# A change to a kernel

A Trainium2 kernel in raw Bass for eight cores. Each change is traced through the code before it is run; then its result is given, and at the end why.

## The inputs

From the reference program:

~~~python
D_MODEL = 1024
BATCH = 4
SEQ = 4096
DEPTH = 1
MEM_LEN = 256
FOX_HEAD_DIM = 64
FOX_WIDTH = D_MODEL // 2
FOX_HEADS = FOX_WIDTH // FOX_HEAD_DIM
HGRN_KDIM = 128
HGRN_VDIM = 128
HGRN_WIDTH = D_MODEL - FOX_WIDTH
HGRN_HEADS = HGRN_WIDTH // HGRN_VDIM
IN_COLS = 3 * FOX_WIDTH + FOX_HEADS + 4 * HGRN_WIDTH
XATTN_HEADS = 4
XATTN_HEAD_DIM = D_MODEL // XATTN_HEADS
D_FF = 2816
CONV_WIDTH = 3
Q_BLOCK = 128
HGRN_CHUNK = 64
LN_EPS = 1e-5
RMS_EPS = 1e-6
ALPHA = (2.0 * DEPTH) ** 0.25
BETA = (8.0 * DEPTH) ** -0.25
def setup_inputs(seed: int = 0) -> dict:
    key = jax.random.key(seed)
    ks = jax.random.split(key, 24)
    f32 = jnp.float32
    nrm = lambda k, shp, s: jax.random.normal(k, shp, f32) * s
    d_is = D_MODEL ** -0.5
    col_scale = jnp.concatenate([
        jnp.ones((2 * FOX_WIDTH,), f32), jnp.full((FOX_WIDTH,), BETA, f32),
        jnp.ones((FOX_HEADS + 2 * HGRN_WIDTH,), f32), jnp.full((HGRN_WIDTH,), BETA, f32),
        jnp.ones((HGRN_WIDTH,), f32)])
    kv_scale = jnp.concatenate([jnp.ones((D_MODEL,), f32), jnp.full((D_MODEL,), BETA, f32)])
    return {
        'x': nrm(ks[0], (BATCH, SEQ, D_MODEL), 1.0),
        'mem': nrm(ks[1], (BATCH, MEM_LEN, D_MODEL), 1.0),
        'w_in': nrm(ks[2], (DEPTH, D_MODEL, IN_COLS), d_is) * col_scale,
        'b_fox_f': jax.random.uniform(ks[3], (DEPTH, FOX_HEADS), f32, 1.0, 4.0),
        'hgrn_lb_logits': nrm(ks[4], (DEPTH + 1, HGRN_WIDTH), 0.5),
        'hgrn_norm_g': 1.0 + nrm(ks[5], (DEPTH, HGRN_WIDTH), 0.02),
        'w_out': nrm(ks[6], (DEPTH, D_MODEL, D_MODEL), d_is * BETA),
        'ln1_g': 1.0 + nrm(ks[7], (DEPTH, D_MODEL), 0.02),
        'ln1_b': nrm(ks[8], (DEPTH, D_MODEL), 0.02),
        'xa_wq': nrm(ks[9], (DEPTH, D_MODEL, D_MODEL), d_is),
        'xa_wkv': nrm(ks[10], (DEPTH, D_MODEL, 2 * D_MODEL), d_is) * kv_scale,
        'xa_wo': nrm(ks[11], (DEPTH, D_MODEL, D_MODEL), d_is * BETA),
        'ln2_g': 1.0 + nrm(ks[12], (DEPTH, D_MODEL), 0.02),
        'ln2_b': nrm(ks[13], (DEPTH, D_MODEL), 0.02),
        'ffn_w_up': nrm(ks[14], (DEPTH, D_MODEL, 2 * D_FF), d_is),
        'ffn_conv_w': nrm(ks[15], (DEPTH, CONV_WIDTH, 2 * D_FF), CONV_WIDTH ** -0.5),
        'ffn_conv_b': nrm(ks[16], (DEPTH, 2 * D_FF), 0.02),
        'ffn_w_down': nrm(ks[17], (DEPTH, D_FF, D_MODEL), D_FF ** -0.5 * BETA),
        'ln3_g': 1.0 + nrm(ks[18], (DEPTH, D_MODEL), 0.02),
        'ln3_b': nrm(ks[19], (DEPTH, D_MODEL), 0.02),
    }
~~~

## The kernel

This version passes the check below. Parts that the changes do not touch are left out, as marked.

~~~python
from contextlib import ExitStack
import numpy as np
import concourse.bass as bass
import concourse.mybir as mybir
from concourse.bass_utils import run_bass_kernel_spmd
F32 = mybir.dt.float32
BF16 = mybir.dt.bfloat16
AF = mybir.ActivationFunctionType
ALU = mybir.AluOpType
D = 1024
NCH = 8
TCTX = 4096
SEG = 514
TP = 4 * SEG
# ... lines 15 to 33 left out
class Signal:
    def __init__(self, sem, by, start, of):
        self.sem, self.by, self.start, self.of = sem, by, start, of
        self.n, self.at, self.known = start, {}, False
    def __call__(self, *event):
        self.n += self.by
        self.at[event] = self.n
        return self.sem, self.by
    def past(self, *event):
        return self.sem, (self.at[event] if self.known else 1)
# ... lines 44 to 49 left out
        before = self.left.get(i)
# ... lines 51 to 69 left out
def build_program():
    nc = bass.Bass("TRN2", target_bir_lowering=False)
    dt_in = lambda n, sh: nc.dram_tensor(n, sh, F32, kind="ExternalInput").ap()
    xP = dt_in("xP", [8, 128, NCH * 512])
    xhP = dt_in("xhP", [128, NCH * 8])
    xn_d = dt_in("xn", [2056, D])
    lnp = dt_in("lnp", [6, D])
    memP = dt_in("memP", [128, NCH * 256])
    wslab = dt_in("wslab", [68, 128, D])
    w_outP = dt_in("w_outP", [128, NCH * D])
    woP = dt_in("woP", [128, NCH * D])
# ... lines 81 to 87 left out
    w_down = dt_in("w_down", [DFF, D])
    out = nc.dram_tensor("out", [2048, D], F32, kind="ExternalOutput").ap()
    x2s = nc.dram_tensor("x2s", [2048, D], F32).ap()
    with ExitStack() as es:
        uid = [0]
        def T(n, sh, dt, stack=es):
            uid[0] += 1
            return stack.enter_context(nc.sbuf_tensor("sb%d_%s" % (uid[0], n), sh, dt))
# ... lines 96 to 110 left out
        ps = [es.enter_context(nc.psum_tensor("ps%d" % i, [128, 512], F32)) for i in range(8)]
        pb = [p.bitcast(BF16) for p in ps]
# ... lines 113 to 121 left out
        BASE = nc.sbuf_base - NCH * TP * 2
        TOP = nc.sbuf_usable_end // 64 * 64
        SLOT = 2064 * 2
        W = nc.alloc_sbuf_tensor_at("W", [128, NCH, D], BF16, offset=TOP - 5 * SLOT)
        KmT = nc.alloc_sbuf_tensor_at("KmT", [128, NCH, 256], BF16, offset=TOP - SLOT)
        Vm = nc.alloc_sbuf_tensor_at("Vm", [128, 2, D], BF16, offset=BASE + NCH * TP * 2)
        def mix():
            with ExitStack() as es_m:
                def at(n, sh, dt, offset):
                    uid[0] += 1
                    return nc.alloc_sbuf_tensor_at("at%d_%s" % (uid[0], n), sh, dt, offset=(offset + 31) // 32 * 32)
# ... lines 133 to 135 left out
                xb = [at("xb%d" % i, [128, NCH, 512], BF16, TOP - 5 * SLOT + 8192 * i) for i in range(2)]
                cs = [at("cs%d" % i, [96, 512], F32, BASE + 3 * TP * 2 + 2048 * i) for i in range(2)]
                spt = at("spt", [96, 512], F32, BASE + 7 * TP * 2)
                rest = at("rest", [96, 512], F32, BASE + 7 * TP * 2 + 2048)
                F = [at("F%d" % i, [96, 512], BF16, BASE + 6 * TP * 2 + 1024 * i) for i in range(2)]
                G = at("G", [96, 512], BF16, BASE + 6 * TP * 2 + 2048)
# ... lines 142 to 146 left out
                QT = [M("QT%d" % i, [128, 512], BF16) for i in range(2)]
                Qh = [M("Qh%d" % i, [128, 8], BF16) for i in range(2)]
                wff = M("wff", [128, NCH, 96], BF16)
                sel = M("sel", [96, 1024], BF16)
                hmask = M("hmask", [128, 28, 8], F32)
# ... lines 152 to 157 stand in the diff
                cqh = M("cqh", [128, 8, 8], F32)
                Bk = [M("Bk%d" % i, [128, 8 * i + 8, 8], F32) for i in range(4)]
                wq = [M("wq%d" % i, [128, 4, 8], F32) for i in range(4)]
                Mh = M("Mh", [128, 2, 28, 8], F32)
                Ph = M("Ph", [128, 2, 28, 8], BF16)
# ... lines 163 to 189 left out
                free = [KT[0][:], V1[0][:].rearrange("p k x n -> p (k x n)"), flat(WA[0])[:, 2048:], flat(WB[0])[:, 2048:]]
                memb = flat(WB[0])[:, 0:2048].rearrange("p (c n) -> p c n", n=256)
                mslab = [f[:, 1024 * i:1024 * i + 1024] for f, m in zip(free, (4, 4, 1, 2)) for i in range(m)]
                assert nc.sbuf_base <= TOP - 5 * SLOT, nc.sbuf_base - TOP + 5 * SLOT
# ... lines 194 to 204 stand in the diff
                po_s = signals("cst_in x_in0 x_in1 xh_in wa_in0 wa_in1 wb_in0 wb_in1 wff_in sel_in w_out_in "
                               "m_in0 m_in1 m_in2 m_in3 m_in4 m_in5 m_in6 m_in7", "pool")
                cst_in, x_in, xh_in, wa_in, wb_in, wff_in, sel_in, w_out_in = (po_s[0], po_s[1:3], po_s[3], po_s[4:6], po_s[6:8], po_s[8],
                                                                               po_s[9], po_s[10])
# ... lines 209 to 212 left out
                def n_steps(n):
                    return 8 * (n % 4) + 8
                STEPS = [(n, s) for n in range(16) for s in range(n_steps(n))]
                FIRST = {n: t for t, (n, s) in reversed(list(enumerate(STEPS)))}
# ... lines 217 to 219 left out
                plan, bank_of, busy = {}, {}, {6: [], 7: []}
                def do(t, *phase):
                    plan.setdefault(t, []).append(phase)
                def fill(t, hold, *phase):
                    while True:
                        free = [b for b in busy if all(t + hold <= t0 or t >= t1 for t0, t1 in busy[b])]
                        if free:
                            b = min(free, key=lambda b: max([t1 for t0, t1 in busy[b] if t1 <= t], default=-100))
                            busy[b].append((t, t + hold))
                            bank_of[phase] = b
                            do(t, *phase)
# ... lines 231 to 233 left out
                for n in range(16):
# ... lines 235 to 240 left out
                    todo += [("turn", a), ("gate", b)] if p == 0 else []
                    todo += [("k", n, 1), ("vi", n, 1, 0), ("vi", n, 1, 1), ("q", n)] + ([("f", n, 0)] if n == 1 else []) + [("f", n, 1)]
                    todo += [("turn", b)] if p == 0 else []
# ... lines 244 to 246 left out
                    for i, ph in enumerate(todo):
                        t = max(t, begin + i * length // len(todo))
                        if ph[0] == "f" and n:
                            t = max(t, f_end[n - 1] + 11)
                        if ph[0] == "turn":
                            t = max(t, gates_at[ph[1]] + (5 if ph[1] % 2 else 4))
                        t = fill(t, 1, *ph)
                        do(t + 1, ph[0] + "_d", *ph[1:])
                        drain[ph] = t + 1
                        if ph[0] == "gate":
                            gates_at[ph[1]] = t
                            do(t + 2, "scan", ph[1])
                            do(t + 3, "split", ph[1])
                            if ph[1] % 2:
                                do(t + 4, "own", ph[1])
                        elif ph == ("turn", b):
                            do(t + 2, "wq", j)
                        elif ph == ("f", n, 0):
                            f0_at = t
                        elif ph == ("f", n, 1):
                            f_at = t + 1
                        elif ph == ("g", n):
                            do(t + 2, "lg", n)
                            lg_at[n] = t + 2
                            if n < 15:
                                do(f0_at + 1, "load", n + 1, 0)
                                do(t + 1, "load", n + 1, 1)
                            else:
                                do(t + 9, "load_w")
                            if j == 0 and p < 3:
                                do(t + 14, "load_p", p + 1)
                    bundle_end = t + 1
                    if n:
                        assert bundle_end <= FIRST[n] + 1, (n, bundle_end, FIRST[n])
                    f_end[n] = f_at
                on = {}
                def put(t, *phase):
                    on[phase] = t
                    do(t, *phase)
# ... lines 286 to 288 left out
                for n in range(16):
                    t = f_end[n]
                    for i, ph in enumerate(("s1", "s2", "s3", "s4")):
                        t = put(behind(t + 1, "kd", n - 1) if ph == "s4" else t + 1, ph, n)
                    put(t + 1, "kf", n)
                    t = put(behind(t + 1, "e_pos", n - 1), "sum", n)
                    put(behind(t + 1, "st_d", n - 2, 2), "ends", n)
# ... lines 296 to 306 left out
                    x = put(behind(x + 1, "st_o", n - 1, 2), "T_d", n)
# ... lines 308 to 311 left out
                    for i in range(3):
                        x = fill(x, 1, "st", n, i)
                        on["st", n, i] = x
                        put(x, "st_o", n, i)
                        put(behind(x + 1, "sb", n - 1, i), "st_d", n, i)
                        assert on["st_d", n, i] == x + 1
# ... lines 318 to 327 left out
                    t = put(behind(t + 1, "mixed", n - 1), "o_d", n)
                    assert t == on["o", n] + 1
                    t = put(behind(t + 1, "ss", n - 1), "square", n)
                    t = fill(t + 1, 1, "ss", n)
                    on["ss", n] = t
                    t = put(behind(t + 1, "gain", n - 1), "ss_d", n)
                    t = put(t + 1, "comb", n)
# ... lines 335 to 340 stand in the diff
                    assert drain["f", n, 0] > max(on["kd", n - 1], on["ktl", n - 1]), (n, drain["f", n, 0], on["kd", n - 1], on["ktl", n - 1])
                    assert drain["qr", n] > on["qe", n - 1], (n, drain["qr", n], on["qe", n - 1])
                    if n > 1:
                        assert drain["vi", n, 0, 0] > max(on["o", n - 2], on["ho", n - 2])
                        assert drain["g", n] > on["mixed", n - 2] and lg_at[n] > on["comb", n - 2]
                    assert on["comb", n] > lg_at[n] and on["qt", n] > drain["qr", n], n
                for p in range(4):
                    t = FIRST[4 * p + 3] + 6
                    do(t - 2, "mh", p)
                    t = fill(t, 1, "hs", p)
                    do(t, "hs_o", p)
                    do(t + 1, "hs_d", p)
                    do(t + 2, "hx", p)
                    t = fill(t + 4, 1, "hv", p)
                    do(t + 1, "hv_d", p)
                    t = fill(t + 2, 1, "ht", p)
                    do(t + 1, "ht_d", p)
                for k in range(3):
                    do(FIRST[13] + 4 + 8 * k, "load_m", (0, 4, 8)[k], (4, 8, 11)[k])
                t = FIRST[15]
                for k in range(8):
                    t = fill(t, 1, "m", k)
                    do(t + 1, "m_d", k)
                    if k < 3:
                        do(t + 1, "load_m", 11 + 2 * k, min(13 + 2 * k, 16))
                    t += 2
# ... lines 367 to 374 stand in the diff
                left = {}
                def take(e, phase, drained, *event):
                    b = bank_of[phase]
                    before = left.get(b)
                    left[b] = (drained, event)
                    if before:
                        e.wait_ge(*before[0].past(*before[1]))
                    return ps[b]
                def go(e, phases, t):
                    for ph in plan.get(t, ()):
                        if ph[0] in phases:
                            phases[ph[0]](e, *ph[1:])
# ... lines 387 to 398 left out
                def pool_load_m(e, first, end):
                    if first == 0:
                        e.wait_ge(*g_ps.past(11))
                        e.wait_ge(*pv.past(FIRST[12] - 1, 1))
                        e.wait_ge(*hv_ps.past(2))
                        e.dma_start(out=memb.rearrange("p c n -> p (c n)"), in_=memP).then_inc(*m_in[0]("mem"))
                    for n in range(first, end):
                        if n >= 11 and n % 2:
                            e.wait_ge(*m_ps.past((n - 11) // 2))
# ... lines 408 to 436 left out
                def pool_states(e, n, k):
                    a, b = ((1, 5), (5, 9), (9, 10))[k]
                    e.wait_ge(*state.past(n, (3, 7, 8)[k]))
                    if k == 0 and n:
                        e.wait_ge(*o_ps.past(n - 1))
                        e.wait_ge(*ho_ps.past(n - 1))
                    e.tensor_copy(out=Sbf[:, a:b, :], in_=Sal[:, a:b, :]).then_inc(*state_b(n, k))
                def pool_mixed(e, n):
                    p, j = n // 4, n % 4
                    e.wait_ge(*gained.past(n))
                    e.tensor_tensor(out=A[:, 4 + p, SEG * j + 2:SEG * j + SEG], in0=osb[:], in1=gf[n % 2][:],
                                    op=ALU.mult).then_inc(*mixed(n))
                def pool(e):
# ... lines 450 to 459 left out
                    phases = {"load": pool_load, "load_p": pool_load_p, "load_m": pool_load_m, "load_w": pool_load_w, "mh": pool_mh, "kf": pool_keys,
                              "kd": pool_keys_decayed, "sb": pool_states, "mixed": pool_mixed}
# ... lines 462 to 464 left out
                def pe_scores(e, t):
# ... lines 466 to 483 left out
                    for x in range(2):
                        r = slice(64 * x, 64 * x + 64)
                        mm = e.matmul(ps[i[x]][:, 0:512 - off], KT[p % 2][r, 128 * kt:128 * kt + 128], QT[n % 2][r, off:512], start=True,
# ... lines 487 to 489 left out
                    if diag:
                        for x in range(2):
                            h = 2 * p + x
                            e.matmul(ps[i[x]][:, 0:512 - off], sel[:, 128 * h:128 * h + 128], F2[j][:, off:512], start=False, stop=False)
                            e.matmul(ps[i[x]][:, 0:128], ident, cst[:, C_TRI:C_TRI + 128], start=False, stop=True).then_inc(*s_ps(t, x))
                def pe_values(e, t):
                    n, s = STEPS[t]
                    p, j = n // 4, n % 4
                    kt, off, diag = step(n, s)
                    first = 8 * j + 4
# ... lines 500 to 506 stand in the diff
                        e.wait_ge(*p_exp.past(t, x))
                        if s == first:
                            e.wait_ge(*scaled.past(n, x))
                        for q in range(off // 128, 4):
                            mm = e.matmul(ps[4 + x][:, 65 * q:65 * q + 65], PT[(2 * t + x) % NPT][:, 128 * q - off:128 * q - off + 128],
                                          V1[p % 2][:, kt, x, :], start=(s == 0), stop=(s == first - 1 or kt == first + q),
                                          skip_group_check=True)
                        mm.then_inc(*pv(t, x))
# ... lines 515 to 522 left out
                def pe_decays_turned(e, b):
                    take(e, ("turn", b), ckd, *(("q", b) if b % 2 == 0 else (b,)))
                    pt = pb[bank_of["turn", b]]
# ... lines 526 to 578 left out
                def pe_halo_projections(e, p):
                    pt = take(e, ("hp", p), hp_sb, p)
# ... lines 581 to 586 left out
                    mm.then_inc(*hp_ps(p))
                def pe_out_turned(e, n):
                    take(e, ("ot", n), ot_sb, n)
                    pt = pb[bank_of["ot", n]]
                    e.wait_ge(*normed.past(n, 1))
# ... lines 592 to 594 left out
                def pe_halo_scores(e, p):
                    take(e, ("hs", p), sh_d, p)
                    e.wait_ge(*hp_sb.past(p))
# ... lines 598 to 646 left out
                def pe_sums(e, n, k):
                    take(e, ("st", n, k), *((state, n, 4 * k + 3) if k < 2 else (hsd, n)))
# ... lines 649 to 661 left out
                def pe_halo_out(e, n):
                    pt = take(e, ("ho", n), hfin, "o", n)
                    e.wait_ge(*hsd.past(n))
                    e.wait_ge(*state_b.past(n, 0))
                    e.wait_ge(*qtd.past("e", n))
                    e.matmul(pt[:, 0:2], vt[n % 2][64:128, 3, :], sth[64:128, :], start=True, stop=False)
                    e.matmul(pt[:, 0:2], Sbf[:, 1, :], qe[:, 0:2], start=False, stop=True).then_inc(*ho_ps(n))
                def pe_out(e, n):
                    pt = take(e, ("o", n), o_sb, n)
                    e.wait_ge(*scd.past(n))
                    e.wait_ge(*state_b.past(n, 2))
# ... lines 673 to 679 left out
                    mm.then_inc(*o_ps(n))
                def pe_squares(e, n):
                    pt = take(e, ("ss", n), ssl, n)
                    e.wait_ge(*o_sq.past(n))
                    e.matmul(pt[:, :], ones_v[:], osq[:]).then_inc(*ss_ps(n))
                def pe_memory(e, k):
                    pt = take(e, ("m", k), m_sb, k)
# ... lines 687 to 698 left out
                    mm.then_inc(*m_ps(k))
                def pe_final(e):
                    e.wait_ge(*hfin.past("q"))
                    e.matmul(ps[0][:, 0:32], ones_v[:], ohq[:].rearrange("p h q -> p (h q)")).then_inc(*ss_ps("h"))
                def pe(e):
                    left.clear()
                    phases = {"gate": pe_gate, "turn": pe_decays_turned, "k": pe_key, "vi": pe_value, "f": pe_forget, "q": pe_query,
                              "qr": pe_query_r, "g": pe_out_gate, "hp": pe_halo_projections, "ot": pe_out_turned, "hs": pe_halo_scores,
                              "hs_o": pe_halo_scores_odd, "hv": pe_halo_values, "ht": pe_halo_turned, "T": pe_keys_turned,
                              "sc": pe_chunk_scores, "st": pe_sums, "st_o": pe_sums_odd, "ho": pe_halo_out, "o": pe_out,
# ... lines 709 to 715 left out
                def act_exps(e, t):
# ... lines 717 to 721 left out
                    for x in range(2):
                        no = 2 * t + x
                        if no >= NPT:
                            e.wait_ge(*pv.past((no - NPT) // 2, (no - NPT) % 2))
                        e.wait_ge(*s_ps.past(t, x))
                        e.activation(out=PT[no % NPT][:, 0:512 - off], in_=ps[sring.of.get((t, x), 0)][:, 0:512 - off], func=AF.Exp,
# ... lines 728 to 756 left out
                def act_ends(e, n):
                    e.wait_ge(*cumd.past(n))
                    if n >= 2:
                        e.wait_ge(*state.past(n - 2, 9))
# ... lines 761 to 774 left out
                def act_out_gate(e, n):
                    e.wait_ge(*g_sb.past(n))
                    if n >= 2:
                        e.wait_ge(*comb.past(n - 2))
# ... lines 779 to 786 left out
                def act_square(e, n):
                    e.wait_ge(*o_sb.past(n))
                    if n:
                        e.wait_ge(*ss_ps.past(n - 1))
                    e.activation(out=osq[:], in_=osb[:], func=AF.Square).then_inc(*o_sq(n))
                def act_scale(e, n):
                    e.wait_ge(*ss_ps.past(n))
                    if n:
                        e.wait_ge(*gained.past(n - 1))
                    e.activation(out=lm[:], in_=bank("ss", n)[:, :], func=AF.Ln, bias=RMS_EPS).then_inc(*ssl(n))
                def act_scaled(e, n):
                    e.wait_ge(*comb.past(n))
                    e.activation(out=lm[:], in_=lm[:], func=AF.Exp).then_inc(*eu(n))
# ... lines 800 to 804 left out
                def act_final(e):
                    e.wait_ge(*hp_sb.past(3))
                    e.activation(out=lh[:], in_=gh[:], func=AF.Exp, scale=-1.0).then_inc(*hfin_a("e"))
                    e.wait_ge(*hfin_a.past("e"))
                    e.activation(out=lh[:], in_=lh[:], func=AF.Ln, bias=1.0).then_inc(*hfin_a("lg"))
                    e.wait_ge(*ss_ps.past("h"))
                    e.activation(out=qh[:].rearrange("p h q -> p (h q)"), in_=ps[0][:, 0:32], func=AF.Ln, bias=RMS_EPS).then_inc(*hfin_a("l"))
                    e.wait_ge(*comb.past("h"))
                    e.activation(out=qh[:], in_=qh[:], func=AF.Exp).then_inc(*eu("h"))
                def act(e):
                    e.wait_ge(*pp_in.past())
                    e.activation(out=lbt[:, 8:16], in_=pp[:, PP_LBL:PP_LBL + 8], func=AF.Exp).then_inc(*lbexp())
                    phases = {"gate_d": act_gate, "wq": act_wq, "s1": act_s1, "s2": act_s2, "s3": act_s3, "s4": act_s4, "ends": act_ends,
                              "tail_e": act_tail, "e_neg": act_neg, "e_pos": act_pos, "lg": act_out_gate, "T_d": act_keys_turned,
                              "square": act_square, "ss_d": act_scale, "eu": act_scaled, "hx": act_halo, "fin": act_final}
# ... lines 820 to 861 left out
                def dve_decays_turned(e, b):
                    pt = pb[bank_of["turn", b]]
# ... lines 864 to 889 left out
                def dve_key(e, n, k):
                    p, j = n // 4, n % 4
                    if p >= 2 and j == 0 and k == 0:
                        e.wait_ge(*s_ps.past(FIRST[4 * p - 4] - 1, 1))
# ... lines 894 to 897 left out
                def dve_value(e, n, k, half):
                    p, j = n // 4, n % 4
                    if p >= 2 and j == 0 and k == 0 and half == 0:
                        e.wait_ge(*pv.past(FIRST[4 * p - 4] - 1, 1))
                        e.wait_ge(*hv_ps.past(p - 2))
                    if n >= 2 and k == 0 and half == 0:
                        e.wait_ge(*o_ps.past(n - 2))
                        e.wait_ge(*ho_ps.past(n - 2))
# ... lines 906 to 911 left out
                def dve_query(e, n):
                    if n >= 2:
                        e.wait_ge(*s_ps.past(FIRST[n - 1] - 1, 1))
# ... lines 915 to 928 left out
                def dve_out_gate(e, n):
                    e.wait_ge(*g_ps.past(n))
                    if n >= 2:
                        e.wait_ge(*mixed.past(n - 2))
                    e.tensor_scalar(out=gf[n % 2][:], in0=bank("g", n)[:, :], scalar1=-80.0, scalar2=None, op0=ALU.max).then_inc(*g_sb(n))
                def dve_halo_projections(e, p):
                    pt = bank("hp", p)
                    e.wait_ge(*hp_ps.past(p))
# ... lines 937 to 940 left out
                    e.tensor_scalar(out=gh[:, p, :], in0=pt[:, 16:24], scalar1=-80.0, scalar2=None, op0=ALU.max).then_inc(*hp_sb(p))
# ... lines 942 to 968 left out
                def dve_qt(e, n):
# ... lines 970 to 972 left out
                    e.wait_ge(*hp_sb.past(p))
# ... lines 974 to 978 left out
                def dve_qe(e, n):
                    p, j = n // 4, n % 4
                    e.wait_ge(*e_cum.past(n))
                    if n:
                        e.wait_ge(*o_ps.past(n - 1))
                        e.wait_ge(*ho_ps.past(n - 1))
                    e.tensor_tensor(out=qe[:, 0:2], in0=qh[:, p, 2 * j:2 * j + 2], in1=Ec[:, 0:2], op=ALU.mult)
                    e.tensor_tensor(out=qe[:, 2:514], in0=qr[:], in1=Ec[:, 2:514], op=ALU.mult).then_inc(*qtd("e", n))
                def dve_chunk_scores(e, n):
                    e.wait_ge(*sc_ps.past(n))
                    if n:
                        e.wait_ge(*o_ps.past(n - 1))
# ... lines 991 to 993 left out
                def dve_states(e, n, k):
# ... lines 995 to 997 left out
                    if n:
                        e.wait_ge(*state_b.past(n - 1, k))
                    for s in ((0, 1, 2, 3), (4, 5, 6, 7), (8, 9))[k]:
                        sums = bank("st", n, k)[:, 128 * (s % 4):128 * (s % 4) + 128]
                        dst = S0[:] if s == 9 else Sal[:, s + 1, :]
                        if s:
                            e.wait_ge(*state.past(n, s - 1))
                        elif n % 4:
                            e.wait_ge(*state.past(n - 1, 9))
                        else:
                            e.tensor_copy(out=dst, in_=sums).then_inc(*state(n, 0))
                            continue
                        e.scalar_tensor_tensor(out=dst, in0=Sal[:, s, :] if s else S0[:], scalar=el[n % 2][:, s:s + 1], in1=sums,
                                               op0=ALU.mult, op1=ALU.add).then_inc(*state(n, s))
                    if k == 2:
                        if n:
                            e.wait_ge(*ho_ps.past(n - 1))
                        e.tensor_tensor(out=sth[64:128, :], in0=bank("st", n, 2)[64:128, 256:258], in1=cst[64:128, C_HH:C_HH + 2],
                                        op=ALU.mult).then_inc(*hsd(n))
                def dve_halo_out(e, n):
                    p, j = n // 4, n % 4
                    e.wait_ge(*ho_ps.past(n))
                    e.tensor_copy(out=oh[:, p, 2 * j:2 * j + 2], in_=bank("ho", n)[:, 0:2]).then_inc(*hfin("o", n))
                def dve_out(e, n):
                    e.wait_ge(*o_ps.past(n))
                    if n:
                        e.wait_ge(*mixed.past(n - 1))
                    e.tensor_copy(out=osb[:], in_=bank("o", n)[:, :]).then_inc(*o_sb(n))
                def dve_combine(e, n):
                    e.wait_ge(*ssl.past(n))
                    e.wait_ge(*lgd.past(n))
                    e.scalar_tensor_tensor(out=lm[:], in0=lm[:], scalar=-0.5, in1=lg[n % 2][:], op0=ALU.mult,
                                           op1=ALU.subtract).then_inc(*comb(n))
                def dve_gain(e, n):
                    h = n // 4
                    e.wait_ge(*eu.past(n))
                    e.wait_ge(*o_sq.past(n))
                    e.scalar_tensor_tensor(out=osb[:], in0=osb[:], scalar=pp[:, PP_NG + h:PP_NG + h + 1], in1=lm[:], op0=ALU.mult,
                                           op1=ALU.mult).then_inc(*gained(n))
                def dve_scale(e, n):
                    p, j = n // 4, n % 4
                    for x in range(2):
                        if p == 0 and x == 0:
                            e.wait_ge(*wqd.past(j))
                        e.wait_ge(*pv.past(FIRST[n] + 8 * j + 3, x))
# ... lines 1043 to 1057 stand in the diff
                        e.tensor_tensor(out=On[n % 2][:, :, 64 * x:64 * x + 64], in0=o[:, :, 0:64],
                                        in1=rc[x][:].unsqueeze(2).broadcast_to([128, 4, 64]), op=ALU.mult).then_inc(*normed(n, x))
                def dve_out_turned(e, n):
                    p, j = n // 4, n % 4
                    e.wait_ge(*ot_ps.past(n))
                    e.tensor_copy(out=A[:, p, SEG * j + 2:SEG * j + SEG], in_=pb[bank_of["ot", n]][:, 0:512]).then_inc(*ot_sb(n))
                def dve_halo_scores(e, p):
# ... lines 1065 to 1083 left out
                def dve_memory(e, k):
                    e.wait_ge(*m_ps.past(k))
                    if k < 4:
                        e.tensor_copy(out=KmT[:, 2 * k:2 * k + 2, :],
                                      in_=bank("m", k)[:, :].rearrange("p (i n) -> p i n", i=2)).then_inc(*m_sb(k))
                    else:
                        e.tensor_copy(out=Vm[:, :, 256 * (k - 4):256 * (k - 3)],
                                      in_=bank("m", k)[:, :].rearrange("p (m n) -> p m n", m=2)).then_inc(*m_sb(k))
                def dve_final(e):
                    e.wait_ge(*hfin.past("o", 15))
                    e.tensor_tensor(out=ohq[:], in0=oh[:], in1=oh[:], op=ALU.mult).then_inc(*hfin("q"))
                    e.wait_ge(*hfin_a.past("l"))
                    e.wait_ge(*hfin_a.past("lg"))
                    e.scalar_tensor_tensor(out=qh[:], in0=qh[:], scalar=-0.5, in1=lh[:], op0=ALU.mult, op1=ALU.subtract).then_inc(*comb("h"))
                    e.tensor_tensor(out=oh[:], in0=oh[:], in1=gh[:], op=ALU.mult).then_inc(*hfin("g"))
                    e.wait_ge(*eu.past("h"))
                    e.wait_ge(*hfin.past("g"))
# ... lines 1101 to 1103 left out
                    d.then_inc(*hfin("A"))
                def dve(e):
# ... lines 1106 to 1121 left out
                    e.tensor_scalar(out=lbt[:, 4:8], in0=lbt[:, 0:4], scalar1=-1.0, scalar2=1.0, op0=ALU.mult,
                                    op1=ALU.add).then_inc(*misc("oml"))
                    e.wait_ge(*misc.past("oml"))
                    e.tensor_scalar(out=lbt[:, 8:12], in0=lbt[:, 4:8], scalar1=-1.0, scalar2=None, op0=ALU.mult).then_inc(*misc("noml"))
                    phases = {"scan": dve_cumulate, "split": dve_gate_split, "own": dve_own, "turn_d": dve_decays_turned, "k_d": dve_key,
# ... lines 1127 to 1140 stand in the diff
                stage(sg + sp_s + po_s, [sring, ring], pe, act, dve, pool, sp)
        def post(A, W):
            QB5 = [(411 * b, 411 if b < 4 else TP - 411 * 4) for b in range(5)]
            NT = 17
            def rows(t):
# ... lines 1146 to 1150 left out
            def outs(j):
                return min(411, TP - 2 - 411 * j)
            def at(n, sh, dt, offset):
                uid[0] += 1
                return nc.alloc_sbuf_tensor_at("at%d_%s" % (uid[0], n), sh, dt, offset=offset)
# ... lines 1156 to 1162 stand in the diff
            yo = [at("yo%d" % i, [128, D], F32, o_x + 4096 * (3 + i)) for i in range(2)]
            xo = [at("xo%d" % i, [128, D], F32, o_x + 4096 * (5 + i)) for i in range(2)]
            o_r = o_x + 32896
            xin = [at("xin%d" % i, [128, D], F32, o_r + 4096 * i) for i in range(2)]
            y = [at("y%d" % i, [128, D], F32, o_r + 8192 + 4096 * i) for i in range(2)]
            xb = [at("xb%d" % i, [128, D], BF16, o_r + 16384 + 2048 * i) for i in range(2)]
            QX = at("QX", [128, 2, TP], BF16, o_r)
            PX = at("PX", [128, 2, TP], BF16, o_r + 8224)
            rd = [at("rd%d" % i, [128, 412], F32, o_r + 16448 + 1664 * i) for i in range(2)]
            TA = [at("TA%d" % i, [128, 412], F32, o_r + (3328 * i if i < 2 else 8192)) for i in range(3)]
            TG = [at("TG%d" % i, [128, 412], F32, o_r + (3328 * i if i < 2 else 8192) + 1664) for i in range(3)]
            o_w = o_r + 20480
            WU = [at("WU%d" % i, [128, NCH, 128], BF16, o_w + 2048 * i) for i in range(4)]
            gb = at("gb", [128, 2, D], F32, o_w + 8192)
            junk = at("junk", [128, D], BF16, o_w + 16384)
            st = [at("st%d" % i, [128, 8], F32, o_w + 18432 + 32 * i) for i in range(2)]
            assert o_w + 18496 <= o_h
            ident = cst[:, C_ID:C_ID + 128]
            turned = [pb[6], pb[7]]
            sg = signals("y_ps res nmean gmul xn stat cast t_ps xt q_ps q_sb s_ps p_exp d_ps d_inv o_ps o_sb "
                         "u_ps tap conv1 conv0 silu gated")
            (y_ps, res, nmean, gmul, xn, stat, cast, t_ps, xt, q_ps, q_sb, s_ps, p_exp, d_ps, d_inv, o_ps, o_sb,
             u_ps, tap, conv1, conv0, silu, gated) = sg
            sp_s = signals("x_in0 x_in1 x2_out0 x2_out1 x2_out2 x2_out3 gb_in xo_in0 xo_in1 xo_in2 out0 out1", "sp")
            x_in, x2_out, gb_in, x2_in, out_s = sp_s[0:2], sp_s[2:6], sp_s[6], sp_s[7:10], sp_s[10:12]
            po_s = signals("wo_in slab0 slab1 slab2 slab3 wd_in", "pool")
            wo_in, slab_in, wd_in = po_s[0], po_s[1:5], po_s[5]
            ring = Ring([0, 1, 2, 3, 4, 5])
            q_order = [(dc, b) for dc in range(2) for b in range(4)] + [(0, 4), (1, 4)]
            def wait_slab_used(e, n):
                if n < 24:
                    e.wait_ge(*q_ps.past((n - 16) // 2, n % 2, 4))
# ... lines 1195 to 1206 stand in the diff
                    r0, n = rows(t)
                    if t > 4:
                        e.wait_ge(*x2_out[t % 4].past(t - 4))
                    e.wait_ge(*xn.past(1, t))
                    e.dma_start(out=x2s[r0 - 8:r0 - 8 + n, :], in_=X1[t][:]).then_inc(*x2_out[t % 4](t))
                e.dma_start(out=gb[:], in_=lnp[4:6, :].partition_broadcast(128)).then_inc(*gb_in(2))
# ... lines 1213 to 1261 left out
            def pe_rows(e, ln, t, nk, src, wgt):
                for half in range(2):
# ... lines 1264 to 1267 left out
                    for c in range(nk):
# ... lines 1269 to 1273 left out
                        mm = e.matmul(ps[i][0:n, :], lhsT, wgt[:, c, half * 512:(half + 1) * 512],
# ... lines 1275 to 1284 left out
            def pe_q(e, h, dc, b):
# ... lines 1286 to 1293 left out
                for c in range(NCH):
                    mm = e.matmul(ps[i][:, 0:w], WU[n % 4][:, c, :], XT[:, c, c0:c0 + w], start=(c == 0), stop=(c == NCH - 1))
                mm.then_inc(*q_ps(h, dc, b))
            def pe_scores(e, h):
                for b, (c0, w) in enumerate(QB5):
                    e.wait_ge(*q_sb.past(h, 1, b))
                    for mt in range(2):
# ... lines 1301 to 1303 left out
                        for dc in range(2):
                            mm = e.matmul(ps[i][:, 0:w], KmT[:, 2 * h + dc, mt * 128:(mt + 1) * 128], QX[:, dc, c0:c0 + w],
                                          start=(dc == 0), stop=(dc == 1))
                        mm.then_inc(*s_ps(h, mt, b))
            def pe_values(e, h):
                for b, (c0, w) in enumerate(QB5):
# ... lines 1310 to 1313 left out
                    for mt in range(2):
                        mm = e.matmul(ps[i][:, 0:w], ones_1[:], PX[:, mt, c0:c0 + w], start=(mt == 0), stop=(mt == 1))
                    mm.then_inc(*d_ps(h, b))
                    for dv in range(2):
                        i, before = ring.next(o_sb, h, b, dv, tag="o")
                        if before:
                            e.wait_ge(*before[0].past(*before[1]))
                        for mt in range(2):
                            mm = e.matmul(ps[i][:, 0:w], Vm[:, mt, (2 * h + dv) * 128:(2 * h + dv + 1) * 128],
                                          PX[:, mt, c0:c0 + w], start=(mt == 0), stop=(mt == 1))
                        mm.then_inc(*o_ps(h, b, dv))
            def pe_up(e, i, j):
# ... lines 1326 to 1328 left out
                for br in range(2):
# ... lines 1330 to 1335 left out
                    for c in range(NCH):
                        mm = e.matmul(ps[k][:, 0:w], WU[n % 4][:, c, :], XT[:, c, 411 * j:411 * j + w], start=(c == 0),
                                      stop=(c == NCH - 1))
                    mm.then_inc(*u_ps(i, j, br))
            def pe(e):
# ... lines 1341 to 1359 left out
                for t in range(NT):
                    if t:
                        e.wait_ge(*o_sb.past(3, min(4, (cols(t).stop - 1) // 411), 1))
                    else:
                        e.wait_ge(*o_sb.past("halo"))
# ... lines 1365 to 1378 left out
            def act_stat(e, ln, t):
# ... lines 1380 to 1388 left out
                e.activation(out=s[0:n, 4:5], in_=s[0:n, 3:4], func=AF.Ln, bias=LN_EPS, scale=1.0 / D).then_inc(*stat("ln", ln, t))
# ... lines 1390 to 1421 left out
            def act_scores(e, h):
                for b, (c0, w) in enumerate(QB5):
                    for mt in range(2):
                        e.wait_ge(*s_ps.past(h, mt, b))
                        if h:
                            e.wait_ge(*o_ps.past(h - 1, b, 1))
                        e.activation(out=PX[:, mt, c0:c0 + w], in_=ps[ring.of.get(("s", h, mt, b), 0)][:, 0:w], func=AF.Exp,
                                     scale=1.0 / 16.0).then_inc(*p_exp(h, mt, b))
            def act_denominators(e, h):
                for b, (c0, w) in enumerate(QB5):
                    k = 5 * h + b
                    e.wait_ge(*d_ps.past(h, b))
                    if k >= 2:
                        e.wait_ge(*o_sb.past((k - 2) // 5, (k - 2) % 5, 1))
                    e.activation(out=rd[k % 2][:, 0:w], in_=ps[ring.of.get(("d", "ln", h, b), 0)][:, 0:w],
# ... lines 1437 to 1439 left out
            def act_tap(e, i, j, br):
# ... lines 1441 to 1448 left out
                e.activation(out=(TG if br else TA)[k][:, 0:m], in_=ps[ring.of.get(("u", i, j, br), 0)][:, 2:m + 2],
# ... lines 1450 to 1473 left out
            def dve_res(e, ln, t):
# ... lines 1475 to 1489 left out
                for half in range(2):
                    cs = slice(half * 512, (half + 1) * 512)
                    e.wait_ge(*y_ps.past(ln, t, half))
                    e.scalar_tensor_tensor(out=yb[0:n, cs], in0=r[0:n, cs], scalar=ALPHA,
                                           in1=ps[ring.of.get(("y", ln, t, half), 0)][0:n, :], op0=ALU.mult, op1=ALU.add,
                                           accum_out=s[0:n, half:half + 1]).then_inc(*res(ln, t, half))
                e.wait_ge(*res.past(ln, t, 1))
                e.tensor_scalar(out=s[0:n, 2:3], in0=s[0:n, 0:1], scalar1=s[0:n, 1:2], scalar2=-1.0 / D, op0=ALU.add,
                                op1=ALU.mult).then_inc(*nmean(ln, t))
            def dve_gain(e, ln, t):
# ... lines 1500 to 1502 left out
                if t == 0:
                    e.wait_ge(*gb_in.past(ln))
# ... lines 1505 to 1507 left out
                e.scalar_tensor_tensor(out=dst[0:n, :], in0=yb[0:n, :], scalar=st[t % 2][0:n, 2:3], in1=gb[0:n, 0, :], op0=ALU.add,
                                       op1=ALU.mult).then_inc(*gmul(ln, t))
            def dve_shift(e, ln, t):
# ... lines 1511 to 1514 left out
                e.scalar_tensor_tensor(out=dst[0:n, :], in0=dst[0:n, :], scalar=st[t % 2][0:n, 5:6], in1=gb[0:n, 1, :], op0=ALU.mult,
                                       op1=ALU.add).then_inc(*xn(ln, t))
            def dve_norm(e, ln):
                nt = NT if ln < 2 else 16
                for t in range(nt):
                    dve_res(e, ln, t)
                    if t >= 1:
                        dve_shift(e, ln, t - 1)
                    dve_gain(e, ln, t)
                dve_shift(e, ln, nt - 1)
            def dve_q(e, h):
                for dc, b in q_order:
# ... lines 1527 to 1530 left out
                    e.tensor_copy(out=QX[:, dc, c0:c0 + w], in_=ps[ring.of.get(("q", h, dc, b), 0)][:, 0:w]).then_inc(*q_sb(h, dc, b))
            def dve_values(e, h):
                for b, (c0, w) in enumerate(QB5):
                    e.wait_ge(*d_inv.past("exp", h, b))
                    for dv in range(2):
                        e.wait_ge(*o_ps.past(h, b, dv))
                        e.tensor_tensor(out=A[:, 2 * h + dv, c0:c0 + w],
                                        in0=ps[ring.of.get(("o", h, b, dv), 0)][:, 0:w], in1=rd[(5 * h + b) % 2][:, 0:w],
                                        op=ALU.mult).then_inc(*o_sb(h, b, dv))
                    if (h, b) == (3, 3):
                        e.wait_ge(*o_sb.past(3, 3, 1))
                        e.tensor_copy(out=Ah[:].rearrange("p c (j q) -> p c j q", q=2),
                                      in_=A[:].rearrange("p c (j n) -> p c j n", n=SEG)[:, :, :, 0:2]).then_inc(*o_sb("halo"))
            def dve_conv(e, i, j):
                k = (5 * i + j) % 3
                m = outs(j)
                for step, made, c0 in ((1, conv1, 1), (0, conv0, 0)):
                    for br, buf in ((0, TA[k]), (1, TG[k])):
# ... lines 1549 to 1554 left out
                        e.scalar_tensor_tensor(out=buf[:, 0:m], in0=ps[ring.of.get(("u", i, j, br), 0)][:, c0:c0 + m],
                                               scalar=pp[:, cw:cw + 1], in1=buf[:, 0:m], op0=ALU.mult,
                                               op1=ALU.add).then_inc(*made(i, j, br))
            def dve(e):
                dve_norm(e, 0)
# ... lines 1560 to 1564 left out
                dve_norm(e, 1)
# ... lines 1566 to 1568 left out
                dve_norm(e, 2)
# ... lines 1570 to 1573 left out
def _host_inputs(x, mem, w_in, b_fox_f, hgrn_lb_logits, hgrn_norm_g, w_out, ln1_g, ln1_b, xa_wq, xa_wkv, xa_wo,
# ... lines 1575 to 1577 left out
    def slabs(w):
        return w.reshape(NCH, 128, -1, 128).transpose(2, 1, 0, 3).reshape(-1, 128, D)
    def rows_of(w):
        return np.ascontiguousarray(w.reshape(NCH, 128, -1).transpose(1, 0, 2).reshape(128, -1))
    wff = np.zeros((D, 96), np.float32)
# ... lines 1583 to 1610 left out
    up = slabs(f(ffn_w_up)[0]).reshape(2, NFT, 128, D).transpose(1, 0, 2, 3).reshape(-1, 128, D)
    wslab = np.concatenate([slabs(f(xa_wkv)[0]), slabs(f(xa_wq)[0]), up])
    lnp = np.stack([f(v)[0] for v in (ln1_g, ln1_b, ln2_g, ln2_b, ln3_g, ln3_b)])
    shared = dict(winA=winA, winB=winB, wffP=rows_of(wff), selP=sel, w_outP=rows_of(f(w_out)[0]), woP=rows_of(f(xa_wo)[0]), wslab=wslab,
                  lnp=lnp, w_down=f(ffn_w_down)[0], cst=cst)
# ... lines 1616 to 1618 left out
    for core in range(8):
        b, s = core // 2, core % 2
        xc = x[b] if s else np.concatenate([np.zeros((512, D), np.float32), x[b, 0:3584]])
# ... lines 1622 to 1633 left out
def kernel(**inputs):
# ... lines 1635 to 1637 left out
    out = np.empty((4, 4096, D), np.float32)
# ... lines 1639 to 1644 left out
~~~

## The check

Each version is built for the chip and then run in the instruction-level simulator with its race detector on. The run must end, and the outputs must be finite and agree with the reference within bounds. A version can fail by a data race, a semaphore race, a deadlock, NaN or inf, wrong values, a read of memory that it has not written, or a refusal by the build. The simulator fills memory that was never written with NaN and refuses most reads of bytes that still belong to an earlier tile. The race detector takes semaphore waits and drains, with what follows from them, as order. Queue order serves between TensorE's matmuls and transposes, except in the row-tile case below; on another engine it does not order a compute instruction's write after an earlier compute instruction's read, whatever the distance. It also counts as data races, when nothing orders them, two engines on one PSUM bank and 32-partition quadrant, reads included; two matmuls from different row tiles of one tiling mode into one bank and quadrant; and two Pool instructions in which different Q7 cores both read or both write the same 16 partitions, the cores being counted from each operand's start partition. A wait on an engine's compute instruction covers its earlier compute instructions. Most reads of SBUF or PSUM bytes last written under another tensor's name are refused, padding included.

## Change 1, to the kernel above

~~~diff
--- before.py
+++ after.py
@@ -152,6 +152,7 @@
                 PT = [M("PT%d" % i, [128, 512], BF16) for i in range(NPT)]
                 On = [M("On%d" % i, [128, 4, 128], BF16) for i in range(2)]
                 rc = [M("rc%d" % i, [128, 4], F32) for i in range(2)]
+                Os = [M("Os%d" % i, [128, 260], F32) for i in range(2)]
                 rch = M("rch", [8, 2], F32)
                 F2 = [M("F2_%d" % i, [96, 512], BF16) for i in range(4)]
                 ck = M("ck", [128, 32, 8], F32)
@@ -194,11 +195,11 @@
                 sg = signals("lbexp misc init gate_ps gate_exp gate_log cums split t_ps ckd bkd wqd proj_ps proj s_ps p_exp pv scaled "
                              "rcp normed ot_ps ot_sb mh_d hs_ps sh_d ph_exp hv_ps hnorm ht_ps h_sb f_ps zed sig kfac cumd ends tails "
                              "tail_e kdec mids e_neg e_mid e_cum q_ps q_sb qtd ktld g_ps g_sb lgd kt_ps kdT_sb sc_ps scd st_ps "
-                             "state state_b hsd ho_ps o_ps o_sb o_sq ss_ps ssl comb eu gained mixed hfin hfin_a hp_ps hp_sb m_ps m_sb")
+                             "state state_b hsd ho_ps o_ps o_sb o_sq ss_ps ssl comb eu gained mixed hfin hfin_a hp_ps hp_sb copied m_ps m_sb")
                 (lbexp, misc, init, gate_ps, gate_exp, gate_log, cums, split, t_ps, ckd, bkd, wqd, proj_ps, proj, s_ps, p_exp, pv, scaled,
                  rcp, normed, ot_ps, ot_sb, mh_d, hs_ps, sh_d, ph_exp, hv_ps, hnorm, ht_ps, h_sb, f_ps, zed, sig, kfac, cumd, ends, tails,
                  tail_e, kdec, mids, e_neg, e_mid, e_cum, q_ps, q_sb, qtd, ktld, g_ps, g_sb, lgd, kt_ps, kdT_sb, sc_ps, scd, st_ps, state,
-                 state_b, hsd, ho_ps, o_ps, o_sb, o_sq, ss_ps, ssl, comb, eu, gained, mixed, hfin, hfin_a, hp_ps, hp_sb,
+                 state_b, hsd, ho_ps, o_ps, o_sb, o_sq, ss_ps, ssl, comb, eu, gained, mixed, hfin, hfin_a, hp_ps, hp_sb, copied,
                  m_ps, m_sb) = sg
                 sp_s = signals("pp_in hmask_in", "sp")
                 pp_in, hmask_in = sp_s
@@ -335,6 +336,7 @@
                     t = put(t + 1, "eu", n)
                     t = put(t + 1, "gain", n)
                     put(t + 1, "mixed", n)
+                    do(FIRST[n] + n_steps(n), "norm", n)
                     t = fill(FIRST[n] + n_steps(n) + 2, 1, "ot", n)
                     do(t + 1, "ot_d", n)
                 for n in range(1, 16):
@@ -367,8 +369,14 @@
                 t = max(plan) + 1
                 do(t, "fin")
                 FILLS = ("gate", "turn", "k", "vi", "q", "f", "hp", "qr", "g", "T", "sc", "st", "o", "ss", "ot", "hs", "hv", "ht", "ho", "m")
+                def turn(ph):
+                    if ph[0] in ("st_o", "hs_o"):
+                        return 4
+                    if ph[0] in FILLS:
+                        return 3
+                    return 1 if ph[0] == "st_d" else 0 if ph[0].endswith("_d") else 2
                 for t in plan:
-                    plan[t] = sorted(plan[t], key=lambda ph: 2 if ph[0] in ("st_o", "hs_o") else 1 if ph[0] in FILLS else 0)
+                    plan[t] = sorted(plan[t], key=turn)
                 TICKS = range(min(plan), max(plan) + 1)
                 def bank(*phase):
                     return ps[bank_of[phase]]
@@ -500,7 +508,7 @@
                     if t == 0:
                         e.wait_ge(*init.past(1))
                     if s == 0 and n:
-                        e.wait_ge(*normed.past(n - 1, 1))
+                        e.wait_ge(*copied.past(n - 1, 1))
                     if s >= 8 * j:
                         e.wait_ge(*proj.past("vi", n, (s - 8 * j) // 4, s % 4 // 2))
                     for x in range(2):
@@ -1043,15 +1051,24 @@
                         o = ps[4 + x][:, 0:260].rearrange("p (t n) -> p t n", n=65)
                         e.tensor_tensor(out=o, in0=o, in1=wq[j][:, :, 2 * p + x].unsqueeze(2).broadcast_to([128, 4, 65]),
                                         op=ALU.mult).then_inc(*scaled(n, x))
+                def dve_copy_out(e, n):
+                    for x in range(2):
+                        e.wait_ge(*pv.past(FIRST[n] + n_steps(n) - 1, x))
+                        if n:
+                            e.wait_ge(*normed.past(n - 1, x))
+                        e.tensor_copy(out=Os[x][:], in_=ps[4 + x][:, 0:260]).then_inc(*copied(n, x))
                 def dve_norm(e, n):
                     for x in range(2):
-                        e.wait_ge(*pv.past(FIRST[n] + n_steps(n) - 1, x))
-                        o = ps[4 + x][:, 0:260].rearrange("p (t n) -> p t n", n=65)
+                        e.wait_ge(*copied.past(n, x))
+                        o = Os[x][:].rearrange("p (t n) -> p t n", n=65)
                         if n:
                             e.wait_ge(*normed.past(n - 1, x))
                         e.tensor_scalar(out=rc[x][:], in0=o[:, :, 64], scalar1=1e-30, scalar2=None, op0=ALU.max).then_inc(*rcp("max", n, x))
+                    for x in range(2):
                         e.wait_ge(*rcp.past("max", n, x))
                         e.reciprocal(out=rc[x][:], in_=rc[x][:]).then_inc(*rcp(n, x))
+                    for x in range(2):
+                        o = Os[x][:].rearrange("p (t n) -> p t n", n=65)
                         e.wait_ge(*rcp.past(n, x))
                         if n >= 2:
                             e.wait_ge(*ot_ps.past(n - 2))
@@ -1127,14 +1144,14 @@
                               "vi_d": dve_value, "q_d": dve_query, "f_d": dve_forget, "qr_d": dve_query_r, "g_d": dve_out_gate,
                               "hp_d": dve_halo_projections, "sum": dve_sum, "tails": dve_tails, "mids": dve_mids, "ktl": dve_ktl,
                               "qt": dve_qt, "qe": dve_qe, "sc_d": dve_chunk_scores, "st_d": dve_states, "ho_d": dve_halo_out,
-                              "o_d": dve_out, "comb": dve_combine, "gain": dve_gain, "ot_d": dve_out_turned, "hs_d": dve_halo_scores,
+                              "o_d": dve_out, "comb": dve_combine, "gain": dve_gain, "ot_d": dve_out_turned, "norm": dve_norm, "hs_d": dve_halo_scores,
                               "hv_d": dve_halo_norm, "ht_d": dve_halo_turned, "m_d": dve_memory,
                               "fin": dve_final}
                     for t in TICKS:
                         if 0 < t <= len(STEPS):
                             n, s = STEPS[t - 1]
                             if s == n_steps(n) - 1:
-                                dve_norm(e, n)
+                                dve_copy_out(e, n)
                             if s == 8 * (n % 4) + 3:
                                 dve_scale(e, n)
                         go(e, phases, t)
@@ -1156,7 +1173,9 @@
             o_h = TOP - 22 * SLOT
             H = at("H", [128, NFT, SLOT // 2], BF16, o_h)
             X1 = [at("X1_%d" % t, [128, D], F32, o_h + SLOT * t) for t in range(NT)]
+            KmT = at("KmT", [128, NCH, 256], BF16, o_h + SLOT * 21)
             WD = at("WD", [128, NFT, D], BF16, BASE)
+            Vm = at("Vm", [128, 2, D], BF16, BASE + 32896)
             o_x = BASE + 45056
             XT = at("XT", [128, NCH, TP], BF16, o_x)
             xo_in = [at("xo_in%d" % i, [128, D], F32, o_x + 4096 * i) for i in range(3)]
@@ -1195,12 +1214,13 @@
                 else:
                     e.wait_ge(*u_ps.past((n - 24) // 2, 4, n % 2))
             def sp(e):
-                e.dma_start(out=gb[:], in_=lnp[0:2, :].partition_broadcast(128)).then_inc(*gb_in(0))
                 for t in range(NT):
                     r0, n = rows(t)
                     if t >= 2:
                         e.wait_ge(*res.past(0, t - 2, 1))
                     e.dma_start(out=xin[t % 2][0:n, :], in_=xn_d[r0:r0 + n, :]).then_inc(*x_in[t % 2](t))
+                    if t == 1:
+                        e.dma_start(out=gb[:], in_=lnp[0:2, :].partition_broadcast(128)).then_inc(*gb_in(0))
                 e.wait_ge(*xn.past(0, NT - 1))
                 e.dma_start(out=gb[:], in_=lnp[2:4, :].partition_broadcast(128)).then_inc(*gb_in(1))
                 for t in range(1, NT):
~~~

### Trace

1. The hunks, in order.
- Hunk 1 adds SBUF tiles `Os[0..1]`, `[128, 260]` F32, 1040 bytes per partition each.
- Hunk 2 adds the semaphore `copied`, in the same place in the string and in the tuple.
- Hunk 3 adds the phase `("norm", n)` at tick `FIRST[n] + n_steps(n)`.
- Hunk 4 replaces the sort key of `plan[t]` by `turn`, with classes 0 to 4.
- Hunk 5 makes `pe_values` wait on `copied.past(n - 1, 1)` instead of `normed.past(n - 1, 1)`.
- Hunk 6 adds `dve_copy_out` (PSUM banks 4 and 5 into `Os`) and makes `dve_norm` read `Os`, in three loops over x.
- Hunk 7 registers "norm" for DVE and calls `dve_copy_out` where `dve_norm` stood.
- Hunk 8 declares, inside `post`, new tensors `KmT` at `o_h + SLOT * 21` and `Vm` at `BASE + 32896`.
- Hunk 9 moves the first `gb` DMA behind the `xin` DMA of t = 1.

2. `Os`: who writes it before the first read? `e.tensor_copy(out=Os[x][:], in_=ps[4 + x][:, 0:260])` writes all 260 columns of all 128 partitions. `dve_norm` first waits `copied.past(n, x)`, then reads column 64 of each group of 65, and later columns 0:64. Four groups of 65 make 260, so the view lies inside the tile. The operand is one PSUM input with an SBUF F32 output, legal for VectorE. The two tiles hold 2080 bytes; the lines that give the total are left out, and the `assert nc.sbuf_base <= TOP - 5 * SLOT` guards it.

3. Overwriting `Os`. For n = 1, x = 0, the copy waits `normed.past(0, 0)`. The multiply that raises it is the last reader of `Os[0]` for n = 0, and the max read came before it on the same engine, which the wait covers. For n = 15 the wait is on n = 14. For n = 0 there is no earlier reader. Closed by `e.wait_ge(*normed.past(n - 1, x))` in `dve_copy_out`.

4. Can TensorE overwrite bank 4 or 5 before it is copied? At s = 0 of tile n, `pe_values` waits `copied.past(n - 1, 1)`. Event (n - 1, 0) comes before (n - 1, 1) on DVE, so both banks have been read. The old wait covered the reads in `dve_norm`, but those now go to `Os`. The copy itself waits `pv.past(FIRST[n] + n_steps(n) - 1, x)`, so TensorE has finished that bank. The in-place scale comes before the later matmuls through `scaled`. No bank conflict remains.

5. The split loops. For tile n the increments of `rcp` go max 0, max 1, reciprocal 0, reciprocal 1, all on DVE. `Signal.at` records the values in the order of the calls, so `rcp.past("max", n, 0)` becomes the first of four and `rcp.past(n, 0)` the third. Each read of `rc[x]` has its wait: max before reciprocal, reciprocal before multiply. The reuse of `rc[x]` waits `normed.past(n - 1, x)`. Writes of `On[n % 2]` keep their wait on `ot_ps.past(n - 2)`.

6. Order of copy and norm on DVE. Tile 0 has 8 steps, so its last step is t - 1 = 7 and the tick is 8. `dve_copy_out(0)` runs there before `go`, and `go` at tick 8 runs "norm" 0. Tile 1 has 16 steps, so its copy falls on tick 24 and its wait on `normed.past(0, x)` looks back to tick 8. For n = 15 the tick is `len(STEPS)`, which the test `0 < t <= len(STEPS)` admits. No copy waits on a norm that DVE issues later. "ot" is placed at or after two ticks later, and `pe_out_turned` waits `normed.past(n, 1)`.

7. The new sort. Could a drain brought forward in its tick wait for a class 2 phase of the same tick? `drain[ph] = t + 1` puts drains a tick behind their fill. "comb" goes at `put(t + 1, ...)` after "ss_d", and "gain" after "eu". A DVE "st_d" at x + 1 follows its matmul at x, and is placed behind the Pool's "sb" of n - 1 through `behind`, whose body is left out. Class 2 phases such as "ends", "norm" and "qe" move behind drains; those drains wait on PE work of earlier ticks, and where a printed one also waits on a class 2 phase, as "o_d" on `mixed.past(n - 1)` and "ss_d" on `gained.past(n - 1)`, it is placed behind that phase through `behind`. On TensorE the fills keep their order relative to each other and "st_o" and "hs_o" stay last. No cycle is visible; some elided drains cannot be checked, which leaves a small doubt.

8. Hunk 9. At t = 0 and t = 1 no wait precedes the DMAs, so `gb` is issued after two `xin` loads and before the first wait, `res.past(0, 0, 1)`. `dve_res` does not read `gb` in its printed lines. `dve_gain` at t = 0 waits `gb_in.past(ln)`. There is no cycle, and `gb` is written before it is read.

9. Hunk 8, addresses. `o_h = TOP - 22 * SLOT`, so `o_h + SLOT * 21` is `TOP - SLOT`, the offset of the outer `KmT`. `NCH * TP * 2` is 8 * 2056 * 2 = 32896, so `BASE + 32896` is the offset of the outer `Vm`. The shapes agree as well: `[128, 8, 256]` and `[128, 2, 1024]`, BF16. Bytes and layout are the same, so the values would be right if only addresses counted.

10. Hunk 8, names. `at` in `post` does `uid[0] += 1` and allocates `"at%d_%s" % (uid[0], n)`, so the new tensors are named like `at<k>_KmT` and `at<k>_Vm`, not "KmT" and "Vm". Assigning `KmT` and `Vm` in `post` makes them locals, so the nested `pe_scores` and `pe_values` of `post` now mean the new ones.

11. Who writes those bytes under the new names? The projection of the memory is in `mix`: `dve_memory` writes `KmT[:, 2 * k:2 * k + 2, :]` for k = 0 to 3 and `Vm[:, :, 256 * (k - 4):256 * (k - 3)]` for k = 4 to 7. These resolve to the outer tensors "KmT" and "Vm", because the new locals belong to `post` alone. The diff adds no copy into the new tensors. No printed line of `post` writes `KmT` or `Vm`; the printed uses are reads, and the signals of `post` hold no memory projection.

12. The read: in `post`'s `pe_scores`, h = 0, b = 0, mt = 0, dc = 0, the stationary operand is `KmT[:, 0, 0:128]` under the new name. Those bytes were last written under "KmT" by the copy for k = 0. The stated check refuses most reads of bytes last written under another tensor's name. Does some path escape this? `W` and `A` pass into `post` as arguments and keep their names, which is the contrast. Equal addresses do not help. `Vm` in `pe_values` of `post` meets the same refusal later.

13. Weighing. The `mix` changes close on `copied` and `normed`, with a small doubt over the sort. The renamed `KmT` is read on every schedule without a write under its own name, and it stops the run at the first cross-attention score. The refused read of `Vm` lies behind it. The forecast is a failure by a read of another tensor's data.

Verdict before the run: it reads memory that it has not written, or goes out of bounds (chance of passing: 4 in 100).

### Result

The version read memory that it had not written, or went out of bounds.

~~~text
RuntimeError: Attempt to read data for sbuf tensor at215_KmT_14388 (id: 127) accessed memory that's potentially conflicting with
  - KmT_44 (line 126, 
~~~

## Trying a fix

Steps 10 to 12 found this fault. The refused tensor at215_KmT_14388 is the new `KmT` of hunk 8; KmT_44 is the outer tensor at the same `TOP - SLOT`, which `dve_memory` wrote. The message is cut after "(line 126, ". The new `Vm` has the same slip. One repair is to let `post` read the outer names.

~~~diff
--- before.py
+++ after.py
@@ -1174,7 +1174,5 @@
             H = at("H", [128, NFT, SLOT // 2], BF16, o_h)
             X1 = [at("X1_%d" % t, [128, D], F32, o_h + SLOT * t) for t in range(NT)]
-            KmT = at("KmT", [128, NCH, 256], BF16, o_h + SLOT * 21)
             WD = at("WD", [128, NFT, D], BF16, BASE)
-            Vm = at("Vm", [128, 2, D], BF16, BASE + 32896)
             o_x = BASE + 45056
             XT = at("XT", [128, NCH, TP], BF16, o_x)
~~~

Without the two locals, `pe_scores` and `pe_values` of `post` resolve to the outer `KmT` and `Vm`, as in the passing kernel, with the same bytes and shapes. No space total grows. The run got past `mix` and the first norm to reach the refused read, which speaks for `Os`, `copied` and the new sort. What remains is a race that is reported later, or a fault in cross-attention that this one hid. Chance of passing: 88 in 100.

The patched version passed the check.

The run confirms that without both local tensors the rest of the change passes; the patched version was not run on a chip. Only the refusal of `KmT` was seen: that `Vm` would be refused too is inferred from the code, since no run removed `KmT` alone. `post` reads the same addresses as before, so the patch quiets the check without altering the data read. It gives up hunk 8 and adds no order. The forecast's claim that the first run got past the first norm rests partly on left-out waits. No run tested the other hunks one by one.

## Why change 1 failed

The deciding rule is in the stated check: most reads of bytes last written under another tensor's name are refused, whatever the address and the layout, and this matmul's read of `KmT` was one of them. Before the change `post` declared no `KmT` or `Vm` of its own, so its closures used the tensors that `dve_memory` had written. By the code, a chip would read the same addresses with the same layout and get the projected values, so the failure is the checker's objection only (not run on a chip).

The trace in hindsight. The forecast was right, and by the real cause; steps 9 to 12 decided it and hold. Step 7 rested partly on left-out drain bodies. Step 12's first-read position (h = 0, dc = 0) is likely, since the message names the tensor but not the instruction. The patched version keeps `Os`, `copied`, the `turn` sort and the later `gb` load, so the simulator accepts those together; this settles step 7's doubt for the simulator alone.

To carry over. When a change declares a tensor again at the address of one that an earlier phase filled, check which name the writer and the reader resolve to; equal offset and shape do not satisfy a checker that tracks bytes by tensor name.
